# A change to a kernel

A Trainium2 kernel in Tile for eight cores. Each change is traced through the code before it is run; then its result is given, and at the end why.

## The inputs

From the reference program:

~~~python
D_MODEL = 1024
BATCH = 1
SEQ = 512
DEPTH = 2
GDN_HEADS = 8
GDN_HEAD_DIM = 128
GDN_WIDTH = GDN_HEADS * GDN_HEAD_DIM
CONV_K = 4
GDN_CHUNK = 64
DSA_HEADS = 8
DSA_HEAD_DIM = 128
DSA_WIDTH = DSA_HEADS * DSA_HEAD_DIM
IDX_HEADS = 8
IDX_HEAD_DIM = 64
TOPK_MAX = 256
DSA_QBLK = 64
ROPE_THETA = 10000.0
FF_DIM = -(-8 * D_MODEL // (3 * 256)) * 256
NORM_EPS = 1e-6
IN_SIZES = (
    3 * GDN_WIDTH,
    GDN_WIDTH,
    GDN_HEADS,
    GDN_HEADS,
    3 * DSA_WIDTH,
    IDX_HEADS * IDX_HEAD_DIM,
    IDX_HEAD_DIM,
    IDX_HEADS,
    D_MODEL,
    D_MODEL,
)
IN_COLS = 3 * GDN_WIDTH + GDN_WIDTH + 2 * GDN_HEADS + 3 * DSA_WIDTH + IDX_HEADS * IDX_HEAD_DIM + IDX_HEAD_DIM + IDX_HEADS + 2 * D_MODEL
kernel_name = "hybrid_gdn_dsa_gated_block"
_drawn_inputs = setup_float32
def setup_float32(seed: int = 0) -> dict:
    key = jax.random.key(0)
    ks = jax.random.split(key, 15)
    f32 = jnp.float32
    def normal(k, shape, scale):
        return jax.random.normal(k, shape, f32) * scale
    def gain(k, shape):
        return 1.0 + 0.02 * jax.random.normal(k, shape, f32)
    x = normal(ks[0], (BATCH, SEQ, D_MODEL), 1.0)
    norm_mix = gain(ks[1], (DEPTH, D_MODEL))
    w_in = normal(ks[2], (DEPTH, D_MODEL, IN_COLS), D_MODEL ** -0.5)
    conv_w = normal(ks[3], (DEPTH, CONV_K, 3 * GDN_WIDTH), CONV_K ** -0.5)
    a_log = jnp.log(jax.random.uniform(ks[4], (DEPTH, GDN_HEADS), f32, minval=1.0, maxval=16.0))
    dt = jnp.exp(jax.random.uniform(ks[5], (DEPTH, GDN_HEADS), f32, minval=math.log(1e-3), maxval=math.log(1e-1)))
    dt_bias = dt + jnp.log(-jnp.expm1(-dt))
    gdn_norm = gain(ks[6], (DEPTH, GDN_HEAD_DIM))
    w_out_gdn = normal(ks[7], (DEPTH, GDN_WIDTH, D_MODEL), GDN_WIDTH ** -0.5)
    w_out_dsa = normal(ks[8], (DEPTH, DSA_WIDTH, D_MODEL), DSA_WIDTH ** -0.5)
    w_o = normal(ks[9], (DEPTH, D_MODEL, D_MODEL), D_MODEL ** -0.5)
    norm_ffn = gain(ks[10], (DEPTH, D_MODEL))
    w_gate_up = normal(ks[11], (DEPTH, D_MODEL, 2 * FF_DIM), D_MODEL ** -0.5)
    w_down = normal(ks[12], (DEPTH, FF_DIM, D_MODEL), FF_DIM ** -0.5)
    norm_final = gain(ks[13], (D_MODEL,))
    return {"x": x, "norm_mix": norm_mix, "w_in": w_in, "conv_w": conv_w, "a_log": a_log,
            "dt_bias": dt_bias, "gdn_norm": gdn_norm, "w_out_gdn": w_out_gdn, "w_out_dsa": w_out_dsa,
            "w_o": w_o, "norm_ffn": norm_ffn, "w_gate_up": w_gate_up, "w_down": w_down,
            "norm_final": norm_final}
def setup_float32(seed=0):
    import zlib
    import numpy as np
    out = dict(_drawn_inputs(seed))
    spreads = {}
    factors = {'gdn_norm': 4.998, 'norm_final': 7.504, 'norm_ffn': 3.983}
    for name, (base, spread) in spreads.items():
        noise = np.random.default_rng([zlib.crc32(name.encode()), seed]).standard_normal(out[name].shape)
        drawn = base * np.exp(spread * noise) if base else spread * noise
        out[name] = __import__('jax').numpy.asarray(drawn.astype(out[name].dtype))
    for name, factor in factors.items():
        out[name] = (out[name] * factor).astype(out[name].dtype)
    return out
def setup_inputs():
    return {k: jnp.asarray(v).astype(jnp.bfloat16) for k, v in setup_float32(0).items()}
~~~

## The kernel

This version passes the check below. Parts that the changes do not touch are left out, as marked.

~~~python
import math
import numpy as np
import ml_dtypes
import concourse.bass as bass
from concourse import mybir
AF = mybir.ActivationFunctionType
ALU = mybir.AluOpType
BF = mybir.dt.bfloat16
F32 = mybir.dt.float32
G8 = [list(range(8))]
PSUM = bass.MemoryType.PSUM
NEG = -1e30
O_Z, O_A, O_QKVB, O_QI, O_KI, O_WI, O_GA, O_GB = 3072, 4096, 4112, 7184, 7696, 7760, 7768, 8792
# ... lines 14 to 19 left out
def _consts():
    bf = ml_dtypes.bfloat16
    c = {}
    ident = np.eye(128, dtype=np.float32)
    j = np.arange(128)
    triu = (j[:, None] <= j[None, :]).astype(np.float32)
    strict = np.where(j[:, None] < j[None, :], 0.0, NEG).astype(np.float32)
    incl = np.where(j[:, None] <= j[None, :], 0.0, NEG).astype(np.float32)
    lev = []
# ... lines 29 to 31 left out
    r128 = np.zeros((128, 128), np.float32)
    for m in range(64):
        r128[m + 64, m] = -1.0
        r128[m, m + 64] = 1.0
    r64 = np.zeros((128, 128), np.float32)
    for h in range(2):
        for m in range(32):
            r64[h * 64 + m + 32, h * 64 + m] = -1.0
            r64[h * 64 + m, h * 64 + m + 32] = 1.0
    sel0 = np.zeros((128, 128), np.float32)
    sel1 = np.zeros((128, 128), np.float32)
    for q in range(64):
# ... lines 44 to 50 stand in the diff
        swap[q, q + 64] = 1.0
        swap[q + 64, q] = 1.0
    dsel = np.zeros((128, 64), np.float32)
    for q in range(128):
        dsel[q, q % 64] = 1.0
    c["cf"] = np.concatenate([ident, np.ones((128, 128), np.float32), triu, swap, dsel], axis=1).astype(np.float32)
    def rope(dim):
        inv = (1.0 / (10000.0 ** (np.arange(0, dim, 2, dtype=np.float32) / dim))).astype(np.float32)
        ang = np.arange(512, dtype=np.float32)[:, None] * inv[None, :]
# ... lines 60 to 75 left out
def bcast(ap, n, at):
    sh = list(ap.shape)
    return ap.unsqueeze(at).broadcast_to(sh[:at] + [n] + sh[at:])
def kernel(tc, ins, outs):
# ... lines 80 to 83 left out
    V, S, P, T = nc.vector, nc.scalar, nc.gpsimd, nc.tensor
    C = _consts()
    dC = {k: nc.inline_tensor(v, name="c_" + k) for k, v in C.items()}
    pid = nc.sync.partition_id()
    pidv = nc.vector.partition_id()
    LN = "natural_log_exp_and_others"
    ET = mybir.EngineType
    SYNC = mybir.DependencyInfo(mybir.DependencyClass.Sync, mybir.DependencyReason.DATA)
    with ExitStack() as es:
        cp = es.enter_context(tc.sbuf_pool(name="const", bufs=1))
# ... lines 94 to 99 left out
        def psa(shape=(128, 512), dt=F32):
            return pa.tile(list(shape), dt, tag="a", name="psa")
        def psg(shape=(128, 512), dt=F32):
            return pg.tile(list(shape), dt, tag="g", name="psg")
        def psc(shape=(128, 8, 64), dt=F32):
            return pc.tile(list(shape), dt, tag="c", name="psc")
        last = [None]
        def mm(o, lhsT, rhs, **kw):
            last[0] = T.matmul(o, lhsT, rhs, **kw)
        def tr(o, i, idn):
            last[0] = T.transpose(o, i, idn)
        def dma(o, i, after=None):
            r = nc.sync.dma_start(out=o, in_=i)
            if after is not None:
                tc.add_manual_dep(r.ins, after.ins.name, SYNC, reason="pace")
            return r
        def exchange(dst, src, **kw):
            with tc.collective(replica_groups=G8, shared_outs=[dst], sems=1) as cc:
                (recv,) = cc.sems
                cc.remote_dma_broadcast_einops(dst, src, remote_sem=recv, **kw)
                cc.wait_inc(recv, 16, acquire=[dst])
        loads = deque()
        def pump(n, after=None):
            for _ in range(min(n, len(loads))):
                loads.popleft()(after if after is not None else last[0])
        fillers = deque()
        def fill(n):
            while n > 0 and fillers:
                try:
                    next(fillers[0])
                    n -= 1
                except StopIteration:
                    fillers.popleft()
        def drain(gen):
            for _ in gen:
                pass
        x_sb = ap.tile([64, 1024], BF, tag="t2k", name="x_sb", bufs=7)
        dma(x_sb[:], ins["x"][0])
# ... lines 138 to 157 stand in the diff
            q = []
            def t(name, shape):
                def mk():
                    if name not in w:
# ... lines 162 to 164 left out
            def add(tile, dst, src):
                def go(after):
                    dma(dst(tile()), src, after)
                q.append(go)
            qi = t("wqi", [128, 8, 648])
            a = t("wa", [128, 8, 4, 128])
            b = t("wb", [128, 8, 2, 128])
            vb = t("wvab", [128, 8, 130])
            ab = t("wab", [128, 8, 16])
# ... lines 174 to 191 stand in the diff
                src = ins[nm][l].rearrange("(k p) n -> p k n", p=128)
                for qq in range(4):
                    add(o, lambda x, qq=qq: x[:, 2 * qq:2 * qq + 2, :], src[:, 2 * qq:2 * qq + 2, :])
            gu = t("wgu", [128, 8, 2, FC])
            gsrc = ins["w_gate_up"][l].rearrange("(k p) n -> p k n", p=128)
            for s in range(2):
                for hh in range(2):
                    add(gu, lambda x, s=s, hh=hh: x[:, 4 * hh:4 * hh + 4, s, :], gsrc[:, 4 * hh:4 * hh + 4, bass.ds(pid * FC + s * FF, FC)])
            dn = t("wdn", [128, 3, 1024])
            for kt in range(3):
                n = min(128, FC - kt * 128)
                add(dn, lambda x, kt=kt, n=n: x[:n, kt, :], ins["w_down"][l, kt * 128:kt * 128 + n, :])
# ... lines 204 to 216 stand in the diff
        ropea = cp.tile([128, 4, 512], BF, name="ropea")
        hT = [cp.tile([128, 4, 64], F32, name="hT%d" % i) for i in range(2)]
        xps = psa((128, 8, 64), BF)
        for k in range(8):
            tr(xps[:, k, :], x_sb[:, k * 128:(k + 1) * 128], ident[0:64, 0:64])
        for hh in range(2):
# ... lines 223 to 230 stand in the diff
        hgn = cp.tile([128, 2], F32, name="hgn")
        eps1 = cp.tile([128, 1], F32, name="eps1")
        V.memset(eps1[:], EPS)
        eps4 = cp.tile([128, 1], F32, name="eps4")
        V.memset(eps4[:], 4 * EPS)
        nea = cp.tile([128, 2], F32, name="nea")
        dtb = cp.tile([128, 2], F32, name="dtb")
        cdiag = [None, None]
        Yn = [[cp.tile([128, 2, 128], BF, name="Yn%d%d" % (li, hh)) for hh in range(2)] for li in range(7)]
        def build_cdiag(l):
# ... lines 241 to 247 stand in the diff
                self.hg = ap.tile([128, 8, 64], F32, tag="t2k", name="nhg", bufs=7)
                self.ss = psc((128, 64))
            def half(self, i):
                sq = ap.tile([128, 4, 64], BF, tag="nsq", name="nsq", bufs=2)
                S.activation(sq[:], hT[i][:], AF.Square)
                V.tensor_tensor(self.hg[:, 4 * i:4 * i + 4, :], hT[i][:], bcast(self.gain[:, 4 * i:4 * i + 4], 64, 2), op=ALU.mult)
                for k in range(4):
                    mm(self.ss[:], ones, sq[:, k, :], start=(i == 0 and k == 0), stop=(i == 1 and k == 3))
# ... lines 256 to 266 left out
        for l in range(2):
# ... lines 268 to 271 left out
            exchange(hnE[:], hn[:], repeat="R p k f -> S p R k f")
            qips = psa((128, 4, 64))
            for p in range(4):
                for k in range(8):
                    mm(qips[:, p, :], w["wqi"][:, k, p * 128:(p + 1) * 128], hn[:, k, :], start=(k == 0), stop=(k == 7))
            wips = psg((128, 8))
            for k in range(8):
# ... lines 279 to 293 stand in the diff
                        P.memset(Yn[li][hh][:], 0.0)
            for i in range(2):
                V.tensor_copy(w["wvab"][:, :, 128 + i:129 + i], w["wab"][:, :, bass.ds(pidv + 8 * i, 1)])
            qib = mx_.tile([128, 4, 64], BF, tag="qib", name="qib")
            S.copy(qib[:], qips[:])
# ... lines 299 to 301 left out
            for hh in range(2):
# ... lines 303 to 306 left out
            qrps = psa((128, 4, 64))
            mm(qrps[:], r64, qib[:], start=True, stop=True)
            qt1 = mx_.tile([128, 4, 64], F32, tag="qt1", name="qt1")
            V.tensor_tensor(qt1[:], qips[:], bcast(ropeq[:, 0, :], 4, 1), op=ALU.mult)
            qt2 = mx_.tile([128, 4, 64], F32, tag="qt2", name="qt2")
            V.tensor_tensor(qt2[:], qrps[:], bcast(ropeq[:, 1, :], 4, 1), op=ALU.mult)
            qbd = mx_.tile([128, 4, 2, 64], BF, tag="qbd", name="qbd")
            V.memset(qbd[:], 0.0)
            for hh in range(2):
# ... lines 316 to 322 stand in the diff
            xc = mx_.tile([128, 3, 516], BF, tag="xc", name="xc")
            V.memset(xc[:, :, 0:4], 0.0)
            Vt = [mx_.tile([128, 2, 128], BF, tag="Vt%d" % hh, name="Vt") for hh in range(2)]
            Wt = [mx_.tile([128, 2, 128], BF, tag="Wt%d" % hh, name="Wt") for hh in range(2)]
            for hh in range(2):
                P.tensor_copy(Vt[hh][:], bcast(ident, 2, 1))
                P.tensor_copy(Wt[hh][:], bcast(ident, 2, 1))
            y = mx_.tile([128, 3, 512], BF, tag="y", name="y")
            zs = mx_.tile([128, 512], BF, tag="zs", name="zs")
            qg = mx_.tile([128, 3, 512], BF, tag="qg", name="qg")
            kv = ap.tile([128, 1024], BF, tag="t2k", name="kv", bufs=7)
# ... lines 334 to 336 left out
            def proj(wt):
                pr = psa()
                for k in range(8):
                    mm(pr[:], wt[:, k, :], hnE[:, :, k, :], start=(k == 0), stop=(k == 7))
                    if k % 2 == 1 and k < 7:
                        yield pr
                yield pr
            def p_a(s):
# ... lines 345 to 360 stand in the diff
                kib = mx_.tile([128, 512], BF, tag="t1k", name="kib", bufs=6)
                S.copy(kib[:], kips[:])
                kt1 = ap.tile([128, 512], F32, tag="t2k", name="kt1", bufs=7)
                V.tensor_tensor(kt1[:], kips[:], ropei[:, 0, :], op=ALU.mult)
                yield
                krps = psa()
                mm(krps[:], r64, kib[:], start=True, stop=True)
                kt2 = ap.tile([128, 512], F32, tag="t2k", name="kt2", bufs=7)
                V.tensor_tensor(kt2[:], krps[:], ropei[:, 1, :], op=ALU.mult)
                kiT = mx_.tile([128, 512], BF, tag="t1k", name="kiT", bufs=6)
                kiTs.append(kiT)
                V.tensor_tensor(kiT[:], kt1[:], kt2[:], op=ALU.add)
            def logits():
                for p in range(4):
                    lg = psa()
                    mm(lg[:], qbd[:, p].rearrange("p a b -> p (a b)"), kiTs[0][:], start=True, stop=True)
                    S.activation(rl[:, p, :], lg[:], AF.Relu)
                    yield
            def scores():
                scps = psa((128, 256))
                for hf in range(2):
                    for p in range(4):
                        mm(scps[64 * hf:64 * hf + 64, :], wd[:, p, :], rl[:, p, hf * 256:hf * 256 + 256], start=(p == 0), stop=(p == 3))
                    yield
                V.tensor_tensor(score[:], scps[:], cbias[:], op=ALU.add)
                dvef.append(topk())
            def rope_b(s, dst, ci):
                for bps in proj(w["wb"][:, :, s, :]):
                    yield
                bb = mx_.tile([128, 512], BF, tag="t1k", name="bb", bufs=6)
                S.copy(bb[:], bps[:])
                t1 = ap.tile([128, 512], F32, tag="t2k", name="bt1", bufs=7)
# ... lines 393 to 396 left out
                t2 = ap.tile([128, 512], F32, tag="t2k", name="bt2", bufs=7)
                V.tensor_tensor(t2[:], rps[:], ropea[:, ci + 1, :], op=ALU.mult)
                V.tensor_tensor(dst, t1[:], t2[:], op=ALU.add)
            def p_kb():
                yield from rope_b(1, kv[:, 0:512], 0)
                kvE_.append(ap.tile([128, 8, 1024], BF, tag="kvE", name="kvE"))
                exchange(kvE_[0][:], kv[:], repeat="R p f -> S p R f")
            def p_g():
# ... lines 405 to 422 stand in the diff
                wk = mx_.tile([128, 256], F32, tag="wk", name="wk")
                cur = score
                for r in range(16):
                    V.max(top[:, 8 * r:8 * r + 8], cur[:])
                    yield
# ... lines 428 to 436 left out
                V.tensor_reduce(thr[:], mx[:], axis=mybir.AxisListType.X, op=ALU.min)
                V.tensor_scalar(thr[:], thr[:], -1e29, None, op0=ALU.max)
                V.tensor_scalar(bias[:], score[:], thr[:], -1e38, op0=ALU.is_lt, op1=ALU.mult)
            def tk(n):
                while n > 0 and dvef:
                    try:
                        next(dvef[0])
                        n -= 1
# ... lines 445 to 452 stand in the diff
                vab.append(vp)
                for t in range(2):
# ... lines 455 to 467 stand in the diff
            S.activation(spa[:], spa[:], AF.Ln, bias=1.0)
# ... lines 469 to 522 stand in the diff
                S.activation(eu[:, sl], rk[:, sl], AF.Exp, bias=colk[:, c:c + 1])
# ... lines 524 to 565 stand in the diff
                for hh in range(2):
                    yp = psg((128, 2, 64))
                    yps.append(yp)
                    for c in range(2):
                        sl = slice((2 * hh + c) * 128, (2 * hh + c) * 128 + 128)
# ... lines 571 to 577 stand in the diff
                    for c in range(2):
                        wodd = cview(Wt[hh][:, c, :], b, 1)
                        mm(wps[:, c, :], ident, wodd, start=(c == 0), stop=False, skip_group_check=True)
                        mm(wps[:, c, :], Yn[li][hh][:, c, :], wodd, start=False, stop=True, skip_group_check=True)
                    if li < 6:
                        vp = psg((128, 2, 64))
                        for c in range(2):
                            mm(vp[:, c, :], Wt[hh][:, c, :], cview(Yn[li][hh][:, c, :], b, 0), start=True, stop=True)
                        vv = view(Vt[hh][:], b, 0)
                        V.tensor_tensor(vv, vv, vp[:].rearrange("p c (n b) -> p c n b", b=b), op=ALU.add)
# ... lines 588 to 633 stand in the diff
                vn = psg((128, 128))
                mm(vn[:], Wt[c // 2][:, c % 2, :], vt[:, c, :], start=True, stop=(c == 0))
                if c > 0:
                    mm(vn[:], nw[:, sl], St[:], start=False, stop=True)
                vnb = mx_.tile([128, 128], BF, tag="vnb", name="vnb", bufs=2)
# ... lines 639 to 646 stand in the diff
                    if c == 0:
                        V.tensor_copy(Sn[:], dps[:])
                    else:
                        V.scalar_tensor_tensor(Sn[:], St[:], gl[:, c:c + 1], dps[:], op0=ALU.mult, op1=ALU.add)
# ... lines 651 to 670 stand in the diff
            for m in range(8):
                for h in range(8):
# ... lines 673 to 679 stand in the diff
                ya = psa((128, 4, 64))
                s4 = slice(4 * hf, 4 * hf + 4)
# ... lines 682 to 688 stand in the diff
            nm_ = Norm(gffn[l], hf_[:])
            def wo(hf, hs_):
                for m in range(4):
                    for h in hs_:
# ... lines 693 to 707 stand in the diff
                loads.extend(W[1][1])
                pump(2)
                build_cdiag(1)
            act = fp.tile([128, 3, 512], BF, tag="act", name="act")
            for t in range(3):
                n = min(128, FC - t * 128)
                gp, up = psa(), psg()
# ... lines 715 to 719 left out
                fth = ap.tile([128, 512], F32, tag="t2k", name="fth", bufs=7)
                S.activation(fth[:n, :], gp[:n, :], AF.Tanh, scale=0.5)
                fg = ap.tile([128, 512], F32, tag="t2k", name="fg", bufs=7)
# ... lines 723 to 754 left out
        fo = ap.tile([64, 1024], BF, tag="t2k", name="fo", bufs=7)
# ... lines 756 to 760 left out
~~~

## The check

Each version is built for the chip and then run in the instruction-level simulator with its race detector on. The run must end, and the outputs must be finite and agree with the reference within bounds. A version can fail by a data race, a semaphore race, a deadlock, NaN or inf, wrong values, a read of memory that it has not written, or a refusal by the build. The simulator fills memory that was never written with NaN and refuses most reads of bytes that still belong to an earlier tile. Tile gives a tile its slot at its first write; tiles of one tag take their slots in the order in which the code first writes them, while other ready work may be reordered; a deadlock over slots is found when the kernel is built.

## Change 1, to the kernel above

~~~diff
--- before.py
+++ after.py
@@ -44,7 +44,7 @@
         for h in range(2):
             sel0[q, h * 64 + q] = 1.0
             sel1[64 + q, h * 64 + q] = 1.0
-    cb = np.concatenate([ident, np.ones((128, 128), np.float32), strict, incl] + lev + [r128, r64, sel0, sel1], axis=1)
+    cb = np.concatenate([ident, np.ones((128, 128), np.float32), r64, r128, strict, incl] + lev + [sel0, sel1], axis=1)
     c["cb"] = cb.astype(bf)
     swap = np.zeros((128, 128), np.float32)
     for q in range(64):
@@ -138,20 +138,18 @@
         cb = cp.tile([128, 15, 128], BF, name="cb")
         cbsrc = dC["cb"][:, :].rearrange("p (a b) -> p a b", b=128)
         dma(cb[:, 0:2, :], cbsrc[:, 0:2, :])
-        ident, ones, mstrict, mincl = cb[:, 0, :], cb[:, 1, :], cb[:, 2, :], cb[:, 3, :]
-        lev = [cb[:, 4 + i, :] for i in range(7)]
-        r128, r64, sel = cb[:, 11, :], cb[:, 12, :], [cb[:, 13, :], cb[:, 14, :]]
+        ident, ones, r64, r128 = cb[:, 0, :], cb[:, 1, :], cb[:, 2, :], cb[:, 3, :]
+        lev = [cb[:, 6 + i, :] for i in range(7)]
+        mstrict, mincl, sel = cb[:, 4, :], cb[:, 5, :], [cb[:, 13, :], cb[:, 14, :]]
         stage = cp.tile([128, 128], BF, name="stage")
         V.memset(stage[:], 0.0)
         dma(stage[0:16, :], ins["norm_mix"].rearrange("l (k p) -> (l k) p", p=128))
         dma(stage[16:32, :], ins["norm_ffn"].rearrange("l (k p) -> (l k) p", p=128))
         dma(stage[32:40, :], ins["norm_final"].rearrange("(k p) -> k p", p=128))
         dma(stage[40:42, :], ins["gdn_norm"][:, :])
-        for l in range(2):
-            for jj in range(4):
-                dma(stage[64 + 12 * l + 3 * jj:64 + 12 * l + 3 * jj + 3, :],
-                    ins["conv_w"][l, jj].rearrange("(s c) -> s c", s=3)[:, bass.ds(pid * 128, 128)])
-        dma(cb[:, 2:15, :], cbsrc[:, 2:15, :])
+        dma(cb[:, 2:6, :], cbsrc[:, 2:6, :])
+        stage2 = cp.tile([128, 128], BF, name="stage2")
+        V.memset(stage2[:], 0.0)
         def load_layer(l):
             w = {}
             win = ins["w_in"][l].rearrange("(k p) n -> p k n", p=128)
@@ -174,18 +172,19 @@
             g = t("wg", [128, 8, 2, 128])
             def qa(s):
                 add(a, lambda x: x[:, :, s, :], win[:, :, bass.ds(pid * 128 + s * 1024, 128)])
-            add(qi, lambda x: x[:, :, 0:576], win[:, :, O_QI:O_QI + 576])
+            qa(1)
+            add(qi, lambda x: x[:, :, 0:512], win[:, :, O_QI:O_QI + 512])
             add(qi, lambda x: x[:, :, 576:648], win[:, :, O_KI:O_KI + 72])
-            qa(1)
             add(ab, lambda x: x[:], win[:, :, O_A:O_A + 16])
+            add(vb, lambda x: x[:, :, 0:128], win[:, :, bass.ds(pid * 128 + O_QKVB + 2048, 128)])
             qa(0)
-            add(vb, lambda x: x[:, :, 0:128], win[:, :, bass.ds(pid * 128 + O_QKVB + 2048, 128)])
-            qa(2)
+            add(qi, lambda x: x[:, :, 512:576], win[:, :, O_KI:O_KI + 64])
             for s in (1, 0):
                 add(b, lambda x, s=s: x[:, :, s, :], win[:, :, bass.ds(pid * 128 + O_QKVB + s * 1024, 128)])
+            qa(2)
+            qa(3)
             for s in range(2):
                 add(g, lambda x, s=s: x[:, :, s, :], win[:, :, bass.ds(pid * 128 + O_GA + s * 1024, 128)])
-            qa(3)
             first = len(q)
             for nm in ("w_out_dsa", "w_out_gdn", "w_o"):
                 o = t(nm, [128, 8, 1024])
@@ -204,13 +203,10 @@
             return w, q, first
         W = [load_layer(0), load_layer(1)]
         loads.extend(W[0][1])
-        pump(1)
+        pump(3)
         ropeq = cp.tile([128, 2, 64], F32, name="ropeq")
-        dma(ropeq[:], dC["ropei"][:, :, bass.ds(pid * 64, 64)])
         cf = cp.tile([128, 4 * 128 + 64], F32, name="cf")
-        dma(cf[:], dC["cf"][:, :])
         identf, onesf, triuf, swapf, dself = (cf[:, 0:128], cf[:, 128:256], cf[:, 256:384], cf[:, 384:512], cf[:, 512:576])
-        pump(2)
         aldt = cp.tile([128, 2, 2], BF, name="aldt")
         ropei = cp.tile([128, 2, 512], F32, name="ropei")
         cbias = cp.tile([128, 256], F32, name="cbias")
@@ -223,8 +219,9 @@
             V.tensor_copy(hT[hh][:], xps[:, 4 * hh:4 * hh + 4, :])
         vps = psg((128, 128), BF)
         tr(vps[:], stage[:], ident)
-        vec = cp.tile([128, 128], F32, name="vec")
-        V.tensor_copy(vec[:], vps[:])
+        vec = cp.tile([128, 64], F32, name="vec")
+        V.tensor_copy(vec[:], vps[:, 0:64])
+        vec2 = cp.tile([128, 32], F32, name="vec2")
         gmix = [vec[:, 8 * l:8 * l + 8] for l in range(2)]
         gffn = [vec[:, 16 + 8 * l:24 + 8 * l] for l in range(2)]
         gfin = vec[:, 32:40]
@@ -241,7 +238,7 @@
             cdiag[l] = cp.tile([128, 3, 4, 128], BF, tag="cdiag", name="cdiag")
             for s in (1, 0, 2):
                 for jj in range(4):
-                    P.tensor_scalar(cdiag[l][:, s, jj, :], ident, vec[:, 64 + 12 * l + 3 * jj + s:65 + 12 * l + 3 * jj + s], None, op0=ALU.mult)
+                    P.tensor_scalar(cdiag[l][:, s, jj, :], ident, vec2[:, 12 * l + 3 * jj + s:12 * l + 3 * jj + s + 1], None, op0=ALU.mult)
         class Norm:
             def __init__(self, gain, dst):
                 self.gain, self.dst = gain, dst
@@ -279,15 +276,27 @@
                 for hh in range(2):
                     mm(wips[64 * hh:64 * hh + 64, :], hn[:, k, :], w["wqi"][:, k, 640:648], start=(k == 0), stop=(k == 7))
             if l == 0:
+                pump(2)
                 for i in range(2):
-                    dma(aldt[:, i, 0:1], ins["a_log"][i:i + 1, bass.ds(pid, 1)].broadcast_to([128, 1]), last[0])
+                    for jj in range(4):
+                        dma(stage2[12 * i + 3 * jj:12 * i + 3 * jj + 3, :],
+                            ins["conv_w"][i, jj].rearrange("(s c) -> s c", s=3)[:, bass.ds(pid * 128, 128)])
+                for i in range(2):
+                    dma(aldt[:, i, 0:1], ins["a_log"][i:i + 1, bass.ds(pid, 1)].broadcast_to([128, 1]))
                     dma(aldt[:, i, 1:2], ins["dt_bias"][i:i + 1, bass.ds(pid, 1)].broadcast_to([128, 1]))
+                dma(cf[:], dC["cf"][:, :])
+                pump(1)
+                dma(ropeq[:], dC["ropei"][:, :, bass.ds(pid * 64, 64)])
+                dma(cb[:, 6:15, :], cbsrc[:, 6:15, :])
                 pump(1)
                 dma(ropei[:], dC["ropei"][:, :, :])
                 dma(cbias[:], dC["cbias"].rearrange("c p n -> p c n")[:, bass.ds(pid, 1), :].rearrange("p c n -> p (c n)"))
-                pump(4)
+                pump(1)
                 dma(ropea[:], dC["ropea"][:, :, :])
-                pump(4)
+                pump(5)
+                vps2 = psg((128, 32), BF)
+                tr(vps2[:], stage2[0:32, :], ident[0:32, 0:32])
+                V.tensor_copy(vec2[:], vps2[:])
                 build_cdiag(0)
                 for li in range(7):
                     for hh in range(2):
@@ -316,7 +325,7 @@
                 sl = slice(64 * hh, 64 * hh + 64)
                 V.tensor_tensor(qbd[sl, :, hh, :], qt1[sl], qt2[sl], op=ALU.add)
             if l == 0:
-                V.tensor_scalar(hgn[:], vec[:, 40:42], 0.5, None, op0=ALU.mult)
+                V.tensor_copy(hgn[:], vec[:, 40:42])
                 S.activation(nea[:], aldt[:, :, 0], AF.Exp)
                 V.tensor_scalar(nea[:], nea[:], -1.0, None, op0=ALU.mult)
                 V.tensor_copy(dtb[:], aldt[:, :, 1])
@@ -345,16 +354,21 @@
                 for pr in proj(w["wa"][:, :, s, :]):
                     yield
                 S.copy(xc[:, s, 4:516], pr[:])
+            def sigm(pr):
+                th = ap.tile([128, 512], F32, tag="t2k", name="th", bufs=7)
+                S.activation(th[:], pr[:], AF.Exp, scale=-1.0)
+                S.activation(th[:], th[:], AF.Ln, bias=1.0)
+                return th
             def conv(s):
                 cps = psa()
                 for jj in range(4):
                     mm(cps[:], cdiag[l][:, s, jj, :], xc[:, s, 1 + jj:1 + jj + 512], start=(jj == 0), stop=(jj == 3))
                     if jj == 1:
                         yield
-                th = ap.tile([128, 512], F32, tag="t2k", name="th", bufs=7)
-                S.activation(th[:], cps[:], AF.Tanh, scale=0.5)
-                V.scalar_tensor_tensor(y[:, s, :], th[:], 1.0, cps[:], op0=ALU.add, op1=ALU.mult)
-                yield
+                th = sigm(cps)
+                S.activation(th[:], th[:], AF.Exp, scale=-1.0)
+                yield
+                V.tensor_tensor(y[:, s, :], th[:], cps[:], op=ALU.mult)
             def p_ki():
                 for kips in proj(w["wqi"][:, :, 512:640]):
                     yield
@@ -405,18 +419,22 @@
                 for s in range(2):
                     for gps in proj(w["wg"][:, :, s, :]):
                         yield
-                    S.activation(qg[:, 1 + s, :], gps[:], AF.Tanh, scale=0.5)
+                    th = sigm(gps)
+                    S.activation(qg[:, 1 + s, :], th[:], AF.Exp, scale=-1.0)
+                gR_.append(mx_.tile([128, 8, 2, 64], BF, tag="gR", name="gR"))
+                exchange(gR_[0][:], qg[:, 1:3, :].rearrange("p a (s f) -> p a s f", s=8), rearrange="R p a S f -> S p R a f")
             def p_qb():
                 yield from rope_b(0, qg[:, 0, :], 2)
-                qgR_.append(mx_.tile([128, 8, 3, 64], BF, tag="qgR", name="qgR"))
-                exchange(qgR_[0][:], qg[:].rearrange("p a (s f) -> p a s f", s=8), rearrange="R p a S f -> S p R a f")
+                qR_.append(mx_.tile([128, 8, 64], BF, tag="qR", name="qR"))
+                exchange(qR_[0][:], qg[:, 0, :].rearrange("p (s f) -> p s f", s=8), rearrange="R p S f -> S p R f")
             def p_z():
                 for zps in proj(w["wa"][:, :, 3, :]):
                     yield
-                zth = ap.tile([128, 512], F32, tag="t2k", name="zth", bufs=7)
-                S.activation(zth[:], zps[:], AF.Tanh, scale=0.5)
-                V.scalar_tensor_tensor(zs[:], zth[:], 1.0, zps[:], op0=ALU.add, op1=ALU.mult)
-            kvE_, qgR_, dvef = [], [], deque()
+                th = sigm(zps)
+                S.activation(th[:], th[:], AF.Exp, scale=-1.0)
+                yield
+                V.scalar_tensor_tensor(zs[:], th[:], hgn[:, l:l + 1], zps[:], op0=ALU.mult, op1=ALU.mult)
+            kvE_, qR_, gR_, dvef = [], [], [], deque()
             bias = mx_.tile([128, 256], BF, tag="bias", name="bias")
             def topk():
                 top = mx_.tile([128, 128], F32, tag="top", name="top")
@@ -445,8 +463,7 @@
                     except StopIteration:
                         dvef.popleft()
             drain(p_a(1))
-            drain(p_a(0))
-            drain(conv(1))
+            sp = mx_.tile([128, 2, 4], F32, tag="sp", name="sp")
             vab = []
             for tt in range(2):
                 vp = psg((128, 2, 130))
@@ -455,13 +472,9 @@
                     for k in range(8):
                         for i in range(2):
                             mm(vp[64 * i:64 * i + 64, t, :], hnE[:, 2 * (2 * tt + t) + i, k, :], w["wvab"][:, k, :], start=(k == 0), stop=(k == 7))
-                if tt == 0:
-                    drain(conv(0))
-            S.preload_act_table_set(LN)
-            sp = mx_.tile([128, 2, 4], F32, tag="sp", name="sp")
-            for tt in range(2):
-                V.tensor_scalar(sp[:, 0, 2 * tt:2 * tt + 2], vab[tt][:, :, 128], dtb[:, l:l + 1], None, op0=ALU.add)
-                V.tensor_scalar(sp[:, 1, 2 * tt:2 * tt + 2], vab[tt][:, :, 129], -1.0, None, op0=ALU.mult)
+                V.tensor_scalar(sp[:, 0, 2 * tt:2 * tt + 2], vp[:, :, 128], dtb[:, l:l + 1], None, op0=ALU.add)
+                V.tensor_scalar(sp[:, 1, 2 * tt:2 * tt + 2], vp[:, :, 129], -1.0, None, op0=ALU.mult)
+                S.copy(kv[:, 512 + 256 * tt:768 + 256 * tt].rearrange("p (a b) -> p a b", a=2), vp[:, :, 0:128])
             spa = mx_.tile([128, 2, 4], F32, tag="spa", name="spa")
             V.scalar_tensor_tensor(spa[:], sp[:], -1.0, sp[:], op0=ALU.mult, op1=ALU.max)
             S.activation(spa[:], spa[:], AF.Exp, scale=-1.0)
@@ -469,54 +482,44 @@
             V.scalar_tensor_tensor(sp[:], sp[:], 0.0, spa[:], op0=ALU.max, op1=ALU.add)
             g = mx_.tile([128, 4], F32, tag="g", name="g")
             V.tensor_scalar(g[:], sp[:, 0, :], nea[:, l:l + 1], None, op0=ALU.mult)
-            for tt in range(2):
-                S.copy(kv[:, 512 + 256 * tt:768 + 256 * tt].rearrange("p (a b) -> p a b", a=2), vab[tt][:, :, 0:128])
+            drain(conv(1))
             sq = ap.tile([128, 2, 512], BF, tag="t2k", name="gsq", bufs=7)
-            for s in (1, 0):
-                V.tensor_tensor(sq[:, s, :], y[:, s, :], y[:, s, :], op=ALU.mult)
+            V.tensor_tensor(sq[:, 1, :], y[:, 1, :], y[:, 1, :], op=ALU.mult)
+            drain(p_a(0))
             ki = p_ki()
-            for _ in range(4):
-                next(ki)
-            ssps = psg((128, 4, 4))
-            for s in range(2):
-                for c in range(4):
-                    mm(ssps[:, s, c:c + 1], sq[:, s, c * 128:(c + 1) * 128], ones[:, 0:1], start=True, stop=True)
-            mm(ssps[:, 2, :], triuf, g[:], start=True, stop=True)
-            mm(ssps[:, 3, :], onesf, g[:], start=True, stop=True)
+            next(ki)
+            ssps = psg((128, 3, 4))
+            mm(ssps[:, 1, :], triuf, g[:], start=True, stop=True)
+            mm(ssps[:, 2, :], onesf, g[:], start=True, stop=True)
+            gam = mx_.tile([128, 2, 4], F32, tag="gam", name="gam")
+            V.tensor_copy(gam[:], ssps[:, 1:3, :])
+            for c in range(4):
+                mm(ssps[:, 0, c:c + 1], sq[:, 1, c * 128:(c + 1) * 128], ones[:, 0:1], start=True, stop=True)
             kk = psg()
-            qk = psg()
             for c in range(4):
                 sl = slice(c * 128, c * 128 + 128)
                 mm(kk[:, sl], y[:, 1, sl], y[:, 1, sl], start=True, stop=True)
-                mm(qk[:, sl], y[:, 1, sl], y[:, 0, sl], start=True, stop=True)
-            next(ki)
             lnr = mx_.tile([128, 2, 4], F32, tag="lnr", name="lnr")
-            S.activation(lnr[:], ssps[:, 0:2, :], AF.Ln, bias=eps4[:])
-            gam = mx_.tile([128, 2, 4], F32, tag="gam", name="gam")
-            V.tensor_copy(gam[:], ssps[:, 2:4, :])
-            V.tensor_scalar(lnr[:], lnr[:], -0.5, None, op0=ALU.mult)
-            V.tensor_scalar(lnr[:, 0, :], lnr[:, 0, :], -0.5 * math.log(128.0), None, op0=ALU.add)
             lnk = lnr[:, 1, :]
+            S.activation(lnk, ssps[:, 0, :], AF.Ln, bias=eps1[:])
             rows = mx_.tile([128, 2, 4], F32, tag="rows", name="rows")
-            V.tensor_tensor(rows[:], lnr[:], bcast(gam[:, 0, :], 2, 1), op=ALU.add)
             colq = mx_.tile([128, 4], F32, tag="colq", name="colq")
-            V.tensor_tensor(colq[:], lnk, gam[:, 0, :], op=ALU.subtract)
             colk = mx_.tile([128, 4], F32, tag="colk", name="colk")
+            V.scalar_tensor_tensor(rows[:, 1, :], lnk, -0.5, gam[:, 0, :], op0=ALU.mult, op1=ALU.add)
+            V.scalar_tensor_tensor(colq[:], lnk, -0.5, gam[:, 0, :], op0=ALU.mult, op1=ALU.subtract)
             V.tensor_tensor(colk[:], colq[:], sp[:, 1, :], op=ALU.subtract)
+            cq = conv(0)
+            next(cq)
+            next(cq)
             rk = psc((128, 512))
-            rq = psc((128, 512))
             for c in range(4):
                 mm(rk[:, c * 128:(c + 1) * 128], rows[:, 1, c:c + 1].broadcast_to([128, 128]), identf, start=(c == 0), stop=False, skip_group_check=True)
             mm(rk[:], ident, bcast(mstrict, 4, 1), start=False, stop=True, skip_group_check=True)
-            for c in range(4):
-                mm(rq[:, c * 128:(c + 1) * 128], rows[:, 0, c:c + 1].broadcast_to([128, 128]), identf, start=(c == 0), stop=False, skip_group_check=True)
+            drain(cq)
             ke = mx_.tile([128, 2, 4], F32, tag="ke", name="ke")
             V.tensor_copy(ke[:, 0, :], rows[:, 1, :])
             V.tensor_tensor(ke[:, 1, :], colq[:], gam[:, 1, :], op=ALU.add)
-            drain(ki)
             eu = mx_.tile([128, 512], BF, tag="t1k", name="eu", bufs=6)
-            eq = mx_.tile([128, 512], BF, tag="t1k", name="eq", bufs=6)
-            qe = mx_.tile([128, 512], BF, tag="t1k", name="qe", bufs=6)
             U = mx_.tile([128, 512], BF, tag="U", name="U")
             for c in range(4):
                 sl = slice(c * 128, c * 128 + 128)
@@ -524,42 +527,69 @@
                 if c % 2 == 1:
                     s2 = slice(c * 128 - 128, c * 128 + 128)
                     V.tensor_tensor(U[:, s2], kk[:, s2], eu[:, s2], op=ALU.mult)
+            for _ in range(4):
+                next(ki)
             S.activation(ke[:], ke[:], AF.Exp)
-            S.activation(qe[:], rq[:], AF.Exp)
-            mm(rq[:], ident, bcast(mincl, 4, 1), start=False, stop=True, skip_group_check=True)
-            for c in range(4):
-                sl = slice(c * 128, c * 128 + 128)
-                S.activation(eq[:, sl], rq[:, sl], AF.Exp, bias=colq[:, c:c + 1])
             gl = mx_.tile([128, 4], F32, tag="gl", name="gl")
             S.activation(gl[:], gam[:, 1, :], AF.Exp)
             beta = mx_.tile([128, 4], F32, tag="beta", name="beta")
             S.activation(beta[:], sp[:, 1, :], AF.Exp, scale=-1.0)
             QK = mx_.tile([128, 512], BF, tag="QK", name="QK")
-            V.tensor_tensor(QK[:], qk[:], eq[:], op=ALU.mult)
             qd = mx_.tile([128, 512], BF, tag="qd", name="qd")
-            P.tensor_tensor(qd[:], y[:, 0, :], qe[:], op=ALU.mult)
             kE = mx_.tile([128, 4, 128], BF, tag="kE", name="kE")
             kD = mx_.tile([128, 4, 128], BF, tag="kD", name="kD")
             vt = mx_.tile([128, 4, 128], BF, tag="vt", name="vt")
+            def qbranch():
+                V.tensor_tensor(sq[:, 0, :], y[:, 0, :], y[:, 0, :], op=ALU.mult)
+                yield
+                sq_ps = psa((128, 4))
+                for c in range(4):
+                    mm(sq_ps[:, c:c + 1], sq[:, 0, c * 128:(c + 1) * 128], ones[:, 0:1], start=True, stop=True)
+                lnq = lnr[:, 0, :]
+                S.activation(lnq, sq_ps[:], AF.Ln, bias=eps1[:])
+                V.scalar_tensor_tensor(rows[:, 0, :], lnq, -0.5, gam[:, 0, :], op0=ALU.mult, op1=ALU.add)
+                V.tensor_scalar(rows[:, 0, :], rows[:, 0, :], -0.5 * math.log(128.0), None, op0=ALU.add)
+                yield
+                rq = psc((128, 512))
+                for c in range(4):
+                    mm(rq[:, c * 128:(c + 1) * 128], rows[:, 0, c:c + 1].broadcast_to([128, 128]), identf, start=(c == 0), stop=False, skip_group_check=True)
+                    if c == 1:
+                        yield
+                qe = mx_.tile([128, 512], BF, tag="t1k", name="qe", bufs=6)
+                S.activation(qe[:], rq[:], AF.Exp)
+                P.tensor_tensor(qd[:], y[:, 0, :], qe[:], op=ALU.mult)
+                yield
+                yield
+                mm(rq[:], ident, bcast(mincl, 4, 1), start=False, stop=True, skip_group_check=True)
+                qk = psa()
+                for c in range(4):
+                    sl = slice(c * 128, c * 128 + 128)
+                    mm(qk[:, sl], y[:, 1, sl], y[:, 0, sl], start=True, stop=True)
+                eq = mx_.tile([128, 512], BF, tag="t1k", name="eq", bufs=6)
+                for c in range(4):
+                    sl = slice(c * 128, c * 128 + 128)
+                    S.activation(eq[:, sl], rq[:, sl], AF.Exp, bias=colq[:, c:c + 1])
+                yield
+                V.tensor_tensor(QK[:], qk[:], eq[:], op=ALU.mult)
             def ktr():
                 ktp = psa((128, 4, 128), BF)
                 for c in range(4):
                     tr(ktp[:, c, :], y[:, 1, c * 128:c * 128 + 128], ident)
                 V.tensor_tensor(kE[:], ktp[:], bcast(ke[:, 0, :], 128, 2), op=ALU.mult)
-                V.tensor_tensor(kD[:], ktp[:], bcast(ke[:, 1, :], 128, 2), op=ALU.mult)
+                for c in range(4):
+                    S.activation(kD[:, c, :], ktp[:, c, :], AF.Copy, scale=ke[:, 1, c:c + 1])
                 yield
             def vtr():
                 vtp = psa((128, 4, 128), BF)
                 for c in range(4):
                     tr(vtp[:, c, :], y[:, 2, c * 128:c * 128 + 128], ident)
-                S.mul(vt[:], vtp[:], 0.5)
-                yield
-            fillers.extend([logits(), p_kb(), scores(), p_a(2), p_g(), conv(2), p_qb(), ktr(), p_z(), vtr()])
+                S.copy(vt[:], vtp[:])
+                yield
+            fillers.extend([ki, logits(), p_kb(), scores(), p_qb(), qbranch(), p_a(2), p_z(), conv(2), ktr(), p_g(), vtr()])
             def view(t_, b, odd):
                 return t_.rearrange("p c (n two b) -> p c n two b", two=2, b=b)[:, :, :, odd, :]
             def cview(t_, b, odd):
                 return t_.rearrange("p (n two b) -> p n two b", two=2, b=b)[:, :, odd, :]
-            fill(2)
             for li in range(7):
                 b = 1 << li
                 yps = []
@@ -571,7 +601,7 @@
                         mm(yp[:, c, :], U[:, sl], cview(Vt[hh][:, c, :], b, 0), start=True, stop=True)
                     V.tensor_tensor(view(Yn[li][hh][:], b, 0), yp[:].rearrange("p c (n b) -> p c n b", b=b),
                                     bcast(cview(lev[li], b, 0), 2, 1), op=ALU.mult)
-                    tk(1)
+                    tk(2)
                     fill(1)
                 for hh in range(2):
                     wps = psg((128, 2, 64))
@@ -588,46 +618,68 @@
                     S.copy(view(Wt[hh][:], b, 1), wps[:].rearrange("p c (n b) -> p c n b", b=b))
                     tk(2)
                     fill(2)
-                pump(2)
+                    pump(1)
             fill(1000)
-            S.preload_act_table_set(LN)
-            def attn(od):
-                for p in range(4):
-                    sps = psa()
-                    for hh in range(2):
-                        mm(sps[64 * hh:64 * hh + 64, :], qgR_[0][:, 2 * p + hh, 0, :], kvE_[0][:, 2 * p + hh, 0:512], start=True, stop=False, skip_group_check=True)
-                    for hf in range(2):
-                        mm(sps[:, hf * 256:hf * 256 + 256], sel[hf], bias[:], start=False, stop=True, skip_group_check=True)
-                    nmx = mx_.tile([128, 1], F32, tag="nmx", name="nmx", bufs=2)
-                    V.tensor_reduce(nmx[:], sps[:], axis=mybir.AxisListType.X, op=ALU.max, negate=True)
-                    pr = mx_.tile([128, 512], BF, tag="t1k", name="pr", bufs=6)
-                    rs = mx_.tile([128, 1], F32, tag="rs", name="rs", bufs=2)
-                    S.activation(pr[:], sps[:], AF.Exp, bias=nmx[:], accum_out=rs[:])
-                    V.reciprocal(rs[:], rs[:])
-                    V.tensor_scalar(pr[:], pr[:], rs[:], None, op0=ALU.mult)
+            tk(1000)
+            ops_ = psc((128, 512))
+            od = psc()
+            A = {}
+            def a_s(p):
+                sps = psa()
+                for hh in range(2):
+                    mm(sps[64 * hh:64 * hh + 64, :], qR_[0][:, 2 * p + hh, :], kvE_[0][:, 2 * p + hh, 0:512], start=True, stop=False, skip_group_check=True)
+                for hf in range(2):
+                    mm(sps[:, hf * 256:hf * 256 + 256], sel[hf], bias[:], start=False, stop=True, skip_group_check=True)
+                nmx = mx_.tile([128, 1], F32, tag="nmx", name="nmx", bufs=2)
+                V.tensor_reduce(nmx[:], sps[:], axis=mybir.AxisListType.X, op=ALU.max, negate=True)
+                pr = mx_.tile([128, 512], BF, tag="t1k", name="pr", bufs=6)
+                rs = mx_.tile([128, 1], F32, tag="rs", name="rs", bufs=2)
+                S.activation(pr[:], sps[:], AF.Exp, bias=nmx[:], accum_out=rs[:])
+                A[p] = (pr, rs)
+            def a_r(p):
+                pr, rs = A[p]
+                V.reciprocal(rs[:], rs[:])
+                V.tensor_scalar(pr[:], pr[:], rs[:], None, op0=ALU.mult)
+            def a_t(p):
+                pr, _ = A[p]
+                ptp = psa((128, 4, 128), BF)
+                for t in range(4):
+                    tr(ptp[:, t, :], pr[:, t * 128:(t + 1) * 128], ident)
+                pt = mx_.tile([128, 4, 128], BF, tag="t1k", name="pt", bufs=6)
+                S.copy(pt[:], ptp[:])
+                A[p] = pt
+            def a_p(p):
+                for hh in range(2):
+                    h = 2 * p + hh
+                    for t in range(4):
+                        mm(od[:, h, :], kvE_[0][:, h, 512 + t * 128:640 + t * 128], A[p][:, t, hh * 64:hh * 64 + 64], start=(t == 0), stop=(t == 3))
+            def attn():
+                for grp in ([(a_s, 0)], [(a_s, 1), (a_r, 0)], [(a_t, 0), (a_s, 2)], [(a_r, 1), (a_p, 0)], [(a_t, 1), (a_s, 3)],
+                            [(a_r, 2), (a_p, 1)], [(a_t, 2), (a_r, 3)], [(a_p, 2), (a_t, 3)], [(a_p, 3)]):
+                    for f, p in grp:
+                        f(p)
                     yield
-                    ptp = psa((128, 4, 128), BF)
-                    for t in range(4):
-                        tr(ptp[:, t, :], pr[:, t * 128:(t + 1) * 128], ident)
-                    pt = mx_.tile([128, 4, 128], BF, tag="t1k", name="pt", bufs=6)
-                    S.copy(pt[:], ptp[:])
-                    yield
-                    for hh in range(2):
-                        h = 2 * p + hh
-                        for t in range(4):
-                            mm(od[:, h, :], kvE_[0][:, h, 512 + t * 128:640 + t * 128], pt[:, t, hh * 64:hh * 64 + 64], start=(t == 0), stop=(t == 3))
-                    yield
-            ops_ = psc((128, 512))
+            fillers.append(attn())
             nw = mx_.tile([128, 512], BF, tag="nw", name="nw")
             for hh in range(2):
                 nwps = psg((128, 2, 128))
                 for c in range(2):
                     mm(nwps[:, c, :], kE[:, 2 * hh + c, :], Wt[hh][:, c, :], start=True, stop=True)
                 S.mul(nw[:, 256 * hh:256 * hh + 256], nwps[:].rearrange("p a b -> p (a b)"), -1.0)
-            tk(1000)
-            od = psc()
-            fillers.append(attn(od))
             osq = mx_.tile([128, 512], BF, tag="t1k", name="osq", bufs=6)
+            oz = ap.tile([128, 512], F32, tag="t2k", name="oz", bufs=7)
+            ob = mx_.tile([128, 512], BF, tag="ob", name="ob")
+            orr = ap.tile([128, 512], F32, tag="t2k", name="orr", bufs=7)
+            def onorm1(i):
+                s2 = slice(256 * i, 256 * i + 256)
+                V.tensor_tensor(oz[:, s2], ops_[:, s2], zs[:, s2], op=ALU.mult)
+                oss = psg((128, 256))
+                mm(oss[:], ones, osq[:, s2], start=True, stop=True)
+                S.activation(orr[:, s2], oss[:], AF.Ln, scale=1.0 / 128, bias=eps1[:])
+                S.activation(orr[:, s2], orr[:, s2], AF.Exp, scale=-0.5)
+            def onorm2(i):
+                s2 = slice(256 * i, 256 * i + 256)
+                V.tensor_tensor(ob[:, s2], oz[:, s2], orr[:, s2], op=ALU.mult)
             St = None
             for c in range(4):
                 sl = slice(c * 128, c * 128 + 128)
@@ -639,8 +691,8 @@
                 V.tensor_scalar(vnb[:], vn[:], beta[:, c:c + 1], None, op0=ALU.mult)
                 if c > 0:
                     mm(ops_[:, sl], St[:], qd[:, sl], start=False, stop=False, skip_group_check=True)
-                fill(1)
                 if c < 3:
+                    fill(1)
                     dps = psg((128, 128))
                     mm(dps[:], kD[:, c, :], vnb[:], start=True, stop=True)
                     Sn = mx_.tile([128, 128], BF, tag="Sn", name="Sn", bufs=2)
@@ -651,20 +703,18 @@
                     St = Sn
                 mm(ops_[:, sl], vnb[:], QK[:, sl], start=(c == 0), stop=True, skip_group_check=True)
                 S.activation(osq[:, sl], ops_[:, sl], AF.Square)
-                fill(1)
-            pump(3)
-            oss = psg()
-            mm(oss[:], ones, osq[:], start=True, stop=True)
-            orr = ap.tile([128, 512], F32, tag="t2k", name="orr", bufs=7)
-            S.activation(orr[:], oss[:], AF.Ln, scale=1.0 / 128, bias=eps1[:])
-            S.activation(orr[:], orr[:], AF.Exp, scale=-0.5)
-            on = ap.tile([128, 512], F32, tag="t2k", name="on", bufs=7)
-            V.tensor_tensor(on[:], ops_[:], orr[:], op=ALU.mult)
-            ob = mx_.tile([128, 512], BF, tag="ob", name="ob")
-            V.scalar_tensor_tensor(ob[:], on[:], hgn[:, l:l + 1], zs[:], op0=ALU.mult, op1=ALU.mult)
+                if c == 2:
+                    onorm1(0)
+                if c < 3:
+                    fill(1)
+            onorm2(0)
+            onorm1(1)
+            fill(1)
+            onorm2(1)
             oR = mx_.tile([128, 8, 64], BF, tag="oR", name="oR")
             exchange(oR[:], ob[:].rearrange("p (s f) -> p s f", s=8), rearrange="R p S f -> S p R f")
             fill(1000)
+            pump(3)
             oD = mx_.tile([128, 8, 64], BF, tag="oD", name="oD")
             V.tensor_copy(oD[:], od[:])
             yb = psc()
@@ -673,7 +723,7 @@
                     mm(yb[:, m, :], w["w_out_dsa"][:, h, m * 128:(m + 1) * 128], oD[:, h, :], start=(h == 0), stop=(h == 7))
             pump(2)
             mb = ap.tile([128, 8, 64], F32, tag="t2k", name="mb", bufs=7)
-            V.scalar_tensor_tensor(mb[:], qgR_[0][:, :, 2, :], 1.0, yb[:], op0=ALU.add, op1=ALU.mult)
+            V.tensor_tensor(mb[:], gR_[0][:, :, 1, :], yb[:], op=ALU.mult)
             ma = ap.tile([128, 8, 64], F32, tag="t2k", name="ma", bufs=7)
             mg = mx_.tile([128, 8, 64], BF, tag="mg", name="mg")
             for hf in range(2):
@@ -682,7 +732,7 @@
                 for m in range(4):
                     for h in range(8):
                         mm(ya[:, m, :], w["w_out_gdn"][:, h, (4 * hf + m) * 128:(4 * hf + m + 1) * 128], oR[:, h, :], start=(h == 0), stop=(h == 7))
-                V.scalar_tensor_tensor(ma[:, s4, :], qgR_[0][:, s4, 1, :], 1.0, ya[:], op0=ALU.add, op1=ALU.mult)
+                V.tensor_tensor(ma[:, s4, :], gR_[0][:, s4, 0, :], ya[:], op=ALU.mult)
                 V.tensor_tensor(mg[:, s4, :], ma[:, s4, :], mb[:, s4, :], op=ALU.add)
             hf_ = ap.tile([128, 8, 64], BF, tag="hn", name="hf")
             yo = [psa((128, 4, 64)) for _ in range(2)]
@@ -693,15 +743,16 @@
                         mm(yo[hf][:, m, :], w["w_o"][:, h, (4 * hf + m) * 128:(4 * hf + m + 1) * 128], mg[:, h, :], start=(m == 0 and h == 0), stop=(h == 7), skip_group_check=True)
             wo(0, range(4))
             wo(0, range(4, 8))
-            V.scalar_tensor_tensor(hT[0][:], yo[0][:], 0.5, hT[0][:], op0=ALU.mult, op1=ALU.add)
+            V.tensor_tensor(hT[0][:], yo[0][:], hT[0][:], op=ALU.add)
             wo(1, range(8))
             nm_.half(0)
-            V.scalar_tensor_tensor(hT[1][:], yo[1][:], 0.5, hT[1][:], op0=ALU.mult, op1=ALU.add)
+            V.tensor_tensor(hT[1][:], yo[1][:], hT[1][:], op=ALU.add)
             nm_.half(1)
             nm_.finish()
             mctx.__exit__(None, None, None)
             fctx = tc.sbuf_pool(name="ffn%d" % l, bufs=1, reuse_waits="tile")
             fp = fctx.__enter__()
+            S.preload_act_table_set("exp_and_others")
             hfE = ap.tile([128, 8, 8, 64], BF, tag="hnE", name="hfE")
             exchange(hfE[:], hf_[:], repeat="R p k f -> S p R k f")
             if l == 0:
~~~

### Trace

1. Hunks in order.
 - Constants: `cb` columns are reordered and the views follow.
 - Head: `stage` loses conv rows; new `stage2` [128,128], `vec2` [128,32]; `cb[:, 6:15]` loads late.
 - Loader: queue reordered, `wqi` split three ways.
 - `cf`, `ropeq`, conv and `aldt` DMAs move into the `l == 0` block; pump counts change.
 - tanh becomes exp/ln/exp (`sigm`); factors 0.5, 1.0 and 4*EPS go.
 - `qgR` splits into `qR` and `gR`, one more exchange per layer.
 - The q half of the decay work moves into filler `qbranch` (tags "a", "c", t1k).
 - `kD` moves to ScalarE.
 - Attention is software-pipelined; output norm runs in halves.
 - `pump(2)` per `li` becomes `pump(1)` per `hh`; one table preload moves.

2. `cb` indices. The concatenation is ident, ones, r64, r128, strict, incl, seven lev, sel0, sel1: 2+2+2+7+2 = 15, the tile's 15. Views 2, 3, 4, 5, `6 + i` (6..12), 13, 14 match. `r64` is first read at `qrps`, after the 2:6 load. `lev` and `sel` are read in the `li` loop and `a_s`, both traced after the 6:15 load.

3. Conv weights. Row `12 * i + 3 * jj + s` reaches 23; rows 24..31 are zero by the memset. `tr(vps2[:], stage2[0:32, :], ident[0:32, 0:32])` is [32,128] to [128,32] bf16, unit step and even length. `vec2` column `12 * l + 3 * jj + s` is the same number. `build_cdiag(0)` follows the copy. `vec` shrinks to 64 columns; the highest read is 42.

4. Are weights loaded before reads? Layer 0 queue: qa1, qi512, qi72, ab, vb, qa0, qi64, b1, b0, qa2, qa3, g0, g1 = 13. Pumps: 3, then 2, 1, 1, 1, 5 = 13. `qips` reads columns 0:512 and `wips` 640:648, covered by the first three. The `wab` copy follows `pump(2)`. Columns 512:576 receive KI again, as the old 576-wide load placed there (7184+512 = 7696). The rest is 12+4+3 = 19; the `li` loop pumps 14, then 3 and 2: 19. The two of step `w_out_*` order give 12 output loads before `yb`.

5. Layer 1 has 32 entries too. Beyond the printed `pump(2)`, its early pumps are in left-out lines. `first = len(q)` tracks the new 13, but its use is not printed, so this rests open.

6. `cf` and `ropeq` arrive later: can a printed read precede them? `ropeq` is first read at `qt1`, `triuf`, `onesf` and `identf` from `ssps` on, all after the block. Lines 256-271 are not printed. DMA completion is tracked by the tile dependencies, so for readers traced after the loads late issue only delays.

7. Scaling. `y` was 2·silu with `eps4` = 4·EPS; now silu with `eps1`. `vt` drops 0.5. `hgn` drops 0.5 and is folded into `zs`. Gates were 2σ with 0.5 at `hT`; now σ with a plain add. Is any factor applied twice? `ob` = `oz`·`orr` with `oz` = `ops_`·`zs`, and `hgn` appears once. `rows` q is -0.5·lnq + gam - 0.5·ln 128, and `colq` is -0.5·lnk - gam, as before. Every factor balances.

8. Does `sigm` overflow? exp(-x) needs x < -88. Projections and conv sums of normalized activations have order-one scale; the enlarged gains are on other norms. Finite.

9. Generator `ki`. `proj` yields four times (k = 1, 3, 5, 7). One early `next`, then four: the fifth stops at the `yield` after `kt1`. As first filler it then runs `krps`, `kiT` and ends; `logits` follows. No StopIteration escapes. `cq`: first `next` stops at jj 1, second after the last Exp, `drain` multiplies. At most two "a" tiles are open, `ki`'s and `cps`, the number `yo` already holds together.

10. `ssps`: two fp32 groups, the `gam` copy, then four k-sum columns with `start=True` in one bank. The later clears touch bits, not data, and `gam` is already read in trace order; Tile orders engines sharing the bank. `rk`: only c = 0 starts; c = 1..3 overwrite on clear bits, then the mask adds everywhere. `rq` likewise, and `qe` is read before `mincl` is added, as its maths needs.

11. Tag t2k, 7 slots: `kv` lives from the `vp` copies to its exchange, `gsq` until `qbranch`. Beside them at most two rope tiles or one `th` are live: four or five. Counted as a strict ring, `bt2` would land on `kv`'s place and wait for itself; slots come from a free pool, where the dead `th` places serve, so that suspicion ends.

12. Tag t1k, 6 slots, in the recurrence. c=0: `pr0`, then `osq`, then `pr1`. c=1: `pt0`, `pr2`. Live: `osq`, `pr0`, `pr1`, `pt0`, `pr2`, five. c=2: `osq`, `pr1`, `pr2`, `pt1`, `pr3`, five. `rs` has two slots: `rs2` (group 2) needs `rs0`, read by `a_r(0)` in group 1; `rs3` (group 4) needs `rs1`, read in group 3. Each `a_r` precedes its `a_t`, each `a_t` its `a_p`.

13. Tag "c": `rk` ends before `ops_`; `rq` ends in the `li` loop; `ops_` and `od` are two, as `rk` and `rq` were before the change. `yb` follows the last reads of `ops_` and the `oD` copy. `od`'s groups run one h at a time in disjoint columns. `ops_`: c=0 starts and overwrites; later c find clear bits, so `St·qd` overwrites and `vnb·QK` adds.

14. Output norm. `onorm1(0)` runs after c=2 and reads `osq` 0:256, written at c=0 and 1; `onorm1(1)` follows c=3. `ob` is whole before its exchange. `bias` is complete because `tk(1000)` precedes `fillers.append(attn())`.

15. Exchanges. `qR` takes `R p S f -> S p R f`, the shape of `oR`'s. `gR` index 0 is GA, used on `ya`; 1 is GB, used on `yb`: the old 1 and 2. Issue order is identical on all cores and each call asks for one semaphore (`sems=1`). `qR` + `gR` are 1 + 2 KiB, equal to `qgR`.

16. New operands. Each VectorE op has at most one PSUM input (`cps`, `yb`, `ops_`, `yo`). GpSimd's `qd` reads SBUF only. `kD` uses `AF.Copy` with a per-partition scale; the Trainium skill's ScalarE activation page lets ACTIVATE take scale as a [128,1] operand, and `ke` is exponentiated before. Whether the builder restricts Copy is not stated.

17. Tables: the removed LN preloads leave Exp and Ln. The Trainium skill's Activation LUTs page says the back end puts a load before an activation that needs one, so Tanh in the FFN is served.

18. Weighing: no fault follows from a printed line. Open are layer 1's hidden pump count (a missing `dn` load would be G) and Copy's scale operand (H). The riskiest new access is the late constant and conv loading, closed by its `dma` calls, traced ahead of their readers, and the `vec2` copy ahead of `build_cdiag(0)`. The forecast is a pass.

Verdict before the run: it passes the check (chance of passing: 79 in 100).

### Result

The version passed the check.

## Why change 1 passed

A near version read memory that it had not written, or went out of bounds:

~~~text
concourse.bass_interp.WorkerFailure: Worker process crashed during simulation: 1 (exit code 1), 2 (exit code 1), 3 (exit code 1), 4 (exit code 1), 5 (exit code 1), 6 (exit code 1), 7 (exit code 1), 8 (exit code 1)
Worker 1 raised RuntimeError: Attempt to read data for sbuf tensor wqi_133 (id: 11) accessed memory that's uninitialized
(The other workers' errors are in this exception's `raised`, and on stderr.)
~~~

From that version to this one:

~~~diff
--- before.py
+++ after.py
@@ -204,5 +204,5 @@
         W = [load_layer(0), load_layer(1)]
         loads.extend(W[0][1])
-        pump(2)
+        pump(3)
         ropeq = cp.tile([128, 2, 64], F32, name="ropeq")
         cf = cp.tile([128, 4 * 128 + 64], F32, name="cf")
@@ -277,5 +277,5 @@
                     mm(wips[64 * hh:64 * hh + 64, :], hn[:, k, :], w["wqi"][:, k, 640:648], start=(k == 0), stop=(k == 7))
             if l == 0:
-                pump(3)
+                pump(2)
                 for i in range(2):
                     for jj in range(4):
@@ -715,5 +715,5 @@
             exchange(oR[:], ob[:].rearrange("p (s f) -> p s f", s=8), rearrange="R p S f -> S p R f")
             fill(1000)
-            pump(2)
+            pump(3)
             oD = mx_.tile([128, 8, 64], BF, tag="oD", name="oD")
             V.tensor_copy(oD[:], od[:])
~~~

The most fragile place is the third queued load. Change 1 splits `wqi`, so the queue starts `qa(1)`, then columns 0:512, then `576:648` from `O_KI`. `wips` reads `w["wqi"][:, k, 640:648]`, which only that third entry fills. In layer 0 the `pump(3)` in the head emits all three entries before `qips` and `wips`; the next printed pump comes after both.

The near version had `pump(2)` there and `pump(3)` after `wips`. Both give five by that point, but the third load was issued after its reader in program order. The third differing line, `pump(3)` for `pump(2)` after `fill(1000)`, stands after that read in layer 0; it brings the layer's printed pumps from 31 to its 32 entries. The message, "sbuf tensor wqi_133 ... uninitialized", is worker 1's; all eight workers crashed, and the errors of the other seven are not printed. It does not name the columns; 640:648 is likely, since the load of 0:512 was already issued and 512:640 is read later, by `p_ki`.

The rule comes from the code and the message: Tile orders a read after writes traced before it, so a load traced later cannot supply it and the simulator finds unwritten bytes. Before change 1 the first two entries covered 0:576 and 576:648, and `pump(1)` plus `pump(2)` ran in the head, so three entries were out.

On a chip. No chip run of this version is shown, and a pass in the simulator leaves that open.

The trace in hindsight. The forecast was right. Step 4 decided it: "covered by the first three", with 13 early entries recounted. Step 1's "one table preload moves" is false: two `S.preload_act_table_set(LN)` lines go and one for "exp_and_others" comes. The same step is also false where it says that the `aldt` DMAs move into the `l == 0` block: they stood there before, and only come later in it, the two from `a_log` without their `last[0]`. Step 3's "the highest read is 42" is false: `vec[:, 40:42]` ends at column 41. Step 11's "four or five" is false on its own list: `kv`, `gsq` and two rope tiles make four. Step 18 names late constant and conv loading as riskiest; the near version broke on `wqi`. The pass settles for the simulator step 5's layer 1 pumps, which rested on left-out lines, step 8's assumed scale and step 16's Copy scale.

To carry over. When a change splits or reorders a queue of weight loads, count the pumps before each first reader, in trace order, against the entry that fills the exact columns read; an equal total later does not help.
